# A change to a kernel

A Trainium2 kernel in raw Bass. Each change is traced through the code before it is run; then its result is given, and at the end why.

## The inputs

From the reference program:

~~~python
D_MODEL = 1024
BATCH = 1
SEQ = 256
DEPTH = 2
HEAD_DIM = 64
A_HEADS = D_MODEL // 256
B_HEADS = D_MODEL // 256
C_HEADS = D_MODEL // 128
A_WIDTH = A_HEADS * HEAD_DIM
B_WIDTH = B_HEADS * HEAD_DIM
C_WIDTH = C_HEADS * HEAD_DIM
D_MIX = A_WIDTH + B_WIDTH + C_WIDTH
CHUNK = 128
LN_EPS = 1e-5
RW_DECAY_LORA = 64
RW_A_LORA = 64
RW_GATE_LORA = 128
GN_EPS = 64e-5
C_KV_GROUPS = 2
C_Q_PER_GROUP = C_HEADS // C_KV_GROUPS
C_KV_WIDTH = C_KV_GROUPS * HEAD_DIM
CMP_BLOCK = 32
CMP_STRIDE = 16
CMP_HIDDEN = 2 * HEAD_DIM
SLC_BLOCK = 64
SLC_TOPK = 16
WINDOW = 512
Q_BLOCK = 128
NEG_INF = -1e30
FORCE = 1e4
ROPE_THETA = 500000.0
ROPE_DIM = HEAD_DIM // 4
D_FF = 2816
N_EXPERTS = 8
TOP_K = 2
PLE_DIM = 256
RMS_EPS = 1e-6
N_DENSE = (DEPTH + 1) // 2
N_MOE = DEPTH // 2
A_SIZES = (A_WIDTH, A_WIDTH)
B_SIZES = (B_WIDTH, B_WIDTH, B_WIDTH, RW_DECAY_LORA, RW_A_LORA, RW_GATE_LORA)
C_SIZES = (C_WIDTH,) + (C_KV_WIDTH,) * 6 + (3 * C_HEADS,)
A_COLS = 2 * A_WIDTH
N_MIXERS = 4
def setup_inputs(seed=0):
    out = dict(first_inputs(seed))
    for name, value in second_inputs(seed + 1).items():
        if name != "x":
            out[name + "_2"] = value
    return out
def setup_inputs(seed=0):
    import zlib
    import numpy as np
    out = dict(_drawn_inputs(seed))
    spreads = {}
    factors = {'router_b': 2.801,
     'ada_b_2': 3.617,
     'fox_fb_2': 28.376,
     'pool_scale_2': 3.31,
     'ret_gn_g_2': 3.85,
     'conv_b_2': 8.0,
     'conv_ln_g_2': 3.672,
     'conv_ln_b_2': 42.986}
    for name, (base, spread) in spreads.items():
        noise = np.random.default_rng([zlib.crc32(name.encode()), seed]).standard_normal(out[name].shape)
        drawn = base * np.exp(spread * noise) if base else spread * noise
        out[name] = __import__('jax').numpy.asarray(drawn.astype(out[name].dtype))
    for name, factor in factors.items():
        out[name] = (out[name] * factor).astype(out[name].dtype)
    return out
~~~

## The kernel

This version passes the check below. Parts that the changes do not touch are left out, as marked.

~~~python
import contextlib
import math
import numpy as np
import concourse.bass as bass
from concourse import mybir
from concourse.mybir import EngineType
F32 = mybir.dt.float32
I32 = mybir.dt.int32
ALU = mybir.AluOpType
ACT = mybir.ActivationFunctionType
AXX = mybir.AxisListType.X
WORKERS = (EngineType.PE, EngineType.Activation, EngineType.DVE)
P = 128
SEQ, D = 256, 1024
NT = SEQ // P
KD = D // P
HD = 64
FF = 2816
FB = FF // P
# ... lines 20 to 22 left out
NSLOT = 11
NWALK = 4
COLS = SLOT // KD
# ... lines 26 to 39 left out
class Queue:
# ... lines 41 to 44 left out
        self.count, self.met, self.before, self.key = {}, {}, None, f"start_{self.name}"
        self.ins, self.unsignalled = None, False
    def part(self, stage):
        self.close()
        self.key = f"{stage}_{self.name}"
# ... lines 50 to 54 left out
    def wait_ge(self, *signals):
        self.close()
        if not self.book.counting:
            for s in signals:
                self.until(*self.book.value[s])
# ... lines 60 to 62 left out
    def __call__(self, op, *args, **kw):
        self.close()
        if self.ordered and self.before is not None:
# ... lines 66 to 69 left out
    def then_inc(self, signal):
        assert self.unsignalled
        self.unsignalled = False
        n = self.count[self.key] = self.count.get(self.key, 0) + 1
        if not self.book.counting:
            self.ins.then_inc(self.book.sem(self.key), 1)
            assert signal is None or self.book.value[signal] == (self.key, n), signal
        elif signal is not None:
            assert signal not in self.book.value, signal
            self.book.value[signal] = (self.key, n)
        self.before = (self.key, n)
# ... lines 81 to 90 left out
        self.met, self.before = {}, None
# ... lines 92 to 106 left out
def spread(ap, axis, n):
    ap = ap.unsqueeze(axis)
    shape = list(ap.shape)
    shape[axis] = n
    return ap.to_broadcast(shape)
# ... lines 112 to 121 left out
    both, one, two = {}, {}, {}
# ... lines 123 to 159 left out
    both, one, two = const_arrays()
# ... lines 161 to 172 left out
def build(nc, d):
    V, S, T, G = nc.vector, nc.scalar, nc.tensor, nc.gpsimd
# ... lines 175 to 184 left out
    xt_flat = sb("transposed", KD * SEQ)
    xt = xt_flat.rearrange("p (k t) -> p k t", k=KD)
# ... lines 187 to 194 left out
    mods = sb("modulation", 2 * 48 + 16 + KD)
# ... lines 196 to 200 left out
    ps = nc.alloc_psum_tensor("ps", [P, 8, 512], F32)[:, :, :]
    cact, gains = mods[:, 112:112 + KD], mods[:, 96:112]
# ... lines 203 to 224 left out
    PLE_UP_SLOT, PLEG = 0, [1, 2, 3]
    FINAL_SLOT = 4
    SMALL2_SLOT, WIN2, WOUT2 = 3, [0, 1, 2, 0, 1, 2, 0], [1, 2, 0]
    def s1(name):
        at, n = small1[name]
        return slot(SMALL_SLOT)[:, at:at + n]
    def r1(name):
        at, n = rows1[name]
        return slot(ROWS_SLOT)[:, at:at + n]
    def s2(name):
        at, n = small2[name]
        return slot(SMALL2_SLOT)[:, at:at + n]
    def mm(out, stationary, moving, start=True, stop=True):
        return pe(T.matmul, out, stationary, moving, start=start, stop=stop)
    def turn(b, col, src):
        return pe(T.transpose, ps[:, b, col:col + P], src, C("ident"))
    def bank(b, **split):
        return ps[:, b, :].rearrange(f"p ({' '.join(split)} t) -> p {' '.join(split)} t", **split)
    HALVES, PLE_PARTS = ((0, 512), (512, 512)), ((0, COLS), (COLS, COLS), (2 * COLS, D - 2 * COLS))
    def act_squares(s, parts=HALVES, ready="{s}.h{i}{e}"):
        act.part("norm")
        act(S.activation, stat[:, 14:15], stat[:, 13:14], ACT.Sqrt)
        for i in range(NT):
            sums = stat[:, 16 + 4 * i:20 + 4 * i]
            for e, (at, n) in enumerate(parts):
                act.wait_ge(ready.format(s=s, i=i, e=e, n=2 * e + i))
                act(S.activation, xn[:, i, at:at + n], h[:, i, at:at + n], ACT.Square, scale=D ** -0.5,
                    accum_out=sums[:, e:e + 1])
                if e < len(parts) - 1:
                    act.then_inc(f"{s}.square{i}{e}")
            act.wait_ge(f"{s}.sum{i}")
            act(S.activation, stat[:, i:i + 1], sums[:, 0:1], ACT.Sqrt, bias=sums[:, len(parts) - 1:len(parts)]).then_inc(f"{s}.root{i}")
    def dve_sums(s, i, parts=HALVES):
        dve.part("norm")
        sums = stat[:, 16 + 4 * i:20 + 4 * i]
        dve.wait_ge(f"{s}.square{i}{len(parts) - 2}")
        if len(parts) == 3:
            dve(V.tensor_tensor, sums[:, 0:1], sums[:, 0:1], sums[:, 1:2], ALU.add)
        dve(V.tensor_scalar, sums[:, 0:1], sums[:, 0:1], 1e-6, None, ALU.add).then_inc(f"{s}.sum{i}")
    def dve_norm(s, parts=HALVES):
        for i in range(NT):
            dve_sums(s, i, parts)
            dve.wait_ge(f"{s}.root{i}")
            dve(V.reciprocal, stat[:, i:i + 1], stat[:, i:i + 1])
            dve(V.tensor_scalar, diag[:, i, :], C("ident"), stat[:, i:i + 1], None, ALU.mult).then_inc(f"{s}.diag{i}")
    def dve_natural(s):
        dve.part("norm")
        for i in range(NT):
            dve(V.tensor_scalar, xn[:, i, :], h[:, i, :], stat[:, i:i + 1], None, ALU.mult)
        dve.then_inc(f"{s}.natural")
    def pe_turn_h(s):
        pe.part("turn")
        for i in range(NT):
            pe.wait_ge(f"{s}.diag{i}")
            for q in range(2):
# ... lines 280 to 295 stand in the diff
            for q in range(2):
                act.wait_ge(f"{s}.turned{i}{q}")
                act(S.copy, xt[:, 4 * q:4 * q + 4, i * P:(i + 1) * P], bank(2 * i + q, k=4))
            act.then_inc(f"{s}.xt{i}")
    def pe_win(s, t, i, where, width):
        pe.part("win")
        n = min(COLS, width - t * COLS)
        w = slot(where[t])[:, 0:KD * n].rearrange("p (k n) -> p k n", k=KD)
# ... lines 304 to 310 stand in the diff
    def act_z(s, t, i, z, width):
        act.part("win")
        n = min(COLS, width - t * COLS)
        act.wait_ge(f"{s}.proj{t}{i}")
        act(S.copy, z[:, i, t * COLS:t * COLS + n], ps[:, (2 * t + i) % 2, 0:n]).then_inc(f"{s}.z{t}{i}")
    def pe_wout(s, turned, where):
        pe.part("wout")
        for c in range(3):
            w = slot(where[c])
            pe.wait_ge(f"{s}.wout{c}")
            for i in range(NT):
                if c == 0:
                    pe.wait_ge(f"{turned}.xt{i}")
                for q in range(2):
                    for k in range(3 * c, min(3 * c + 3, KD)):
                        mm(ps[:, 4 + 2 * i + q, :], xt[:, k, i * P:(i + 1) * P],
                           w[:, (k - 3 * c) * D + q * 512:(k - 3 * c) * D + (q + 1) * 512], k == 0, k == KD - 1)
                    if c == 2:
                        pe.then_inc(f"{s}.out{i}{q}")
            if c < 2:
                pe.then_inc(f"{s}.used{c}")
    def dve_add_residual(i, q, src):
        dve(V.tensor_tensor, h[:, i, q * 512:(q + 1) * 512], h[:, i, q * 512:(q + 1) * 512], src, ALU.add)
    def dve_gated_add(which, i, q, src):
        tmp = xn[:, i, q * 512:(q + 1) * 512]
        dve(V.tensor_tensor, tmp, src, gates2[:, which, q * 512:(q + 1) * 512], ALU.mult)
        dve_add_residual(i, q, tmp)
    def dve_head_norm(x, n, width, eps, tmp, st, s):
        s1_, s2_ = st[:, 0:n], st[:, 8:8 + n]
        dve(V.tensor_reduce, s1_, x, AXX, ALU.add)
        dve(V.tensor_scalar, s1_, s1_, 1.0 / width, None, ALU.mult)
        dve(V.tensor_tensor, x, x, spread(s1_, 2, width), ALU.subtract)
        dve(V.tensor_tensor, tmp, x, x, ALU.mult)
        dve(V.tensor_reduce, s2_, tmp, AXX, ALU.add)
        dve(V.tensor_scalar, s2_, s2_, 1.0 / width, eps, ALU.mult, ALU.add).then_inc(f"{s}.variance")
    def act_root(ap, n, s):
        act.wait_ge(f"{s}.variance")
        act(S.activation, ap[:, 0:n], ap[:, 0:n], ACT.Sqrt).then_inc(f"{s}.root")
    def dve_head_scale(x, n, width, st, s):
        s2_ = st[:, 8:8 + n]
        dve.wait_ge(f"{s}.root")
        dve(V.reciprocal, s2_, s2_)
        dve(V.tensor_tensor, x, x, spread(s2_, 2, width), ALU.mult)
    ROPE_WORK = [work[:, 20740 + 200 * e:20940 + 200 * e] for e in range(2)]
    def rope_buffers(e):
        w, n = Carve(ROPE_WORK[e]), (8, 32)[e]
        return w(NT), w(NT, n), w(NT, n), n
    def dve_rope_angles(e):
        posf, a, k, n = rope_buffers(e)
        dve.part("rope")
        dve(V.tensor_copy, posf, posi[:, NT * e:NT * e + NT])
        dve(V.tensor_tensor, a, spread(posf, 2, n), spread(C(("inv1", "inv2")[e]), 1, NT), ALU.mult)
        magic = 1.5 * 2 ** 23
        dve(V.tensor_scalar, k, a, 1.0 / (2 * math.pi), magic, ALU.mult, ALU.add)
        dve(V.tensor_scalar, k, k, magic, None, ALU.subtract)
# ... lines 366 to 377 left out
    def dve_rope_turn(e):
# ... lines 379 to 381 left out
        dve(V.tensor_scalar, k, k, -1.0, math.pi / 2, ALU.mult, ALU.add).then_inc(f"rope.turned{e}")
    def act_rope_cos(e):
        _, _, k, _ = rope_buffers(e)
        act.part("rope")
        act.wait_ge(f"rope.turned{e}")
# ... lines 387 to 411 left out
    def pe_weights_turn(pr, flat, g, b, s):
        for e, (m, st) in enumerate(flat[g:g + 4]):
            turn(b, e * P, pr[:, m, st * P:(st + 1) * P])
        pe.then_inc(f"{s}.weights{g // 4}")
    def act_weights_copy(pt, g, b, s):
        act.wait_ge(f"{s}.weights{g // 4}")
        act(S.copy, pt[:, g:g + 4, :], bank(b, a=4)).then_inc(f"{s}.pt{g // 4}")
# ... lines 419 to 504 left out
    def pe_at_turn_q(l, i, what):
# ... lines 506 to 509 left out
        for j in range(4):
            turn(6 + i, j * P, at_q[:, i, j * P:(j + 1) * P])
        pe.then_inc(f"at.{what}{l}{i}")
    def act_at_q(l, i, what):
# ... lines 514 to 516 left out
        act(S.mul, dst[:, i], bank(6 + i, j=4), HD ** -0.5).then_inc(f"at.{what}T{l}{i}")
# ... lines 518 to 528 left out
    def pe_at_turn_k(l):
        pe.part("at")
        pe.wait_ge(f"at.krotated{l}", f"at.rawT{l}1")
        for ty in range(2):
            for i in range(NT):
                turn(6, (2 * ty + i) * P, z1[:, i, ZC + 768 + 256 * ty:ZC + 896 + 256 * ty])
        pe.then_inc(f"at.k{l}")
    def act_at_k(l):
        act.part("at")
        act.wait_ge(f"at.k{l}")
        act(S.copy, at_kT, bank(6, a=2)).then_inc(f"at.kT{l}")
# ... lines 540 to 548 left out
    def pe_at_turn_pairs(l, i):
        pe.part("at")
        pe.wait_ge(f"at.pairs{l}", f"at.rotT{l}{i}")
        for a in range(4):
            turn(6 + i, a * P, at_dup[:, i, a].rearrange("p b d -> p (b d)"))
        pe.then_inc(f"at.turned{l}{i}")
    def act_at_pairs(l, i):
        act.part("at")
        act.wait_ge(f"at.turned{l}{i}")
        src = bank(6 + i, a=4)
# ... lines 559 to 634 left out
    def pe_at_cmp_turn(l):
        pe.part("at")
        pe.wait_ge(f"at.cw{l}")
        for e in range(4):
            turn(6, e * P, at_sc[:, 4 * e:4 * e + 4, :].rearrange("p m n -> p (m n)"))
        pe.then_inc(f"at.cturned{l}")
    def act_at_cmp_turn(l):
        act.part("at")
        act.wait_ge(f"at.cturned{l}")
        act(S.copy, at_pct, bank(6, a=4)).then_inc(f"at.pct{l}")
# ... lines 645 to 743 left out
    def pe_rw_turn_lo(l):
        pe.part("rw")
        pe.wait_ge(f"rw.lo{l}")
        for c in range(2):
            for i in range(NT):
                turn(2, (2 * c + i) * P, rw_lo[:, i, c * P:(c + 1) * P])
        pe.then_inc(f"rw.loturned{l}")
    def act_rw_lo_copy(l):
        act.part("rw")
        act.wait_ge(f"rw.loturned{l}")
        act(S.copy, rw_loT, bank(2, c=2)).then_inc(f"rw.loT{l}")
# ... lines 755 to 810 left out
    def act_rw_decays(l):
# ... lines 812 to 815 left out
        act(S.activation, rw_wn, cum, ACT.Exp, scale=-1.0)
# ... lines 817 to 830 left out
    def pe_rw_turn(l, e):
# ... lines 832 to 840 left out
        for pair in range(2):
            for i in range(NT):
                turn(b, (2 * pair + i) * P, src[:, i, pair * P:(pair + 1) * P])
        pe.then_inc(f"rw.turn{name}{l}")
    def act_rw_turn(l, e):
        act.part("rw")
        name, _, dst, b = RW_TURNS[e]
        act.wait_ge(f"rw.turn{name}{l}")
        act(S.copy, dst, bank(b, a=2, i=NT)).then_inc(f"rw.{name}T{l}")
# ... lines 850 to 873 left out
    def pe_rw_first(l):
        pe.part("rw")
        pe.wait_ge(f"rw.first{l}")
        for g in range(2):
            for e in range(4):
                turn(2 + g, e * P, rw_invT[:, 4 * g + e, :])
            pe.then_inc(f"rw.firstturn{l}{g}")
    def act_rw_first(l):
        act.part("rw")
        for g in range(2):
            act.wait_ge(f"rw.firstturn{l}{g}")
            act(S.copy, rw_inv[:, 4 * g:4 * g + 4, :], bank(2 + g, e=4)).then_inc(f"rw.inv{l}0{g}")
# ... lines 886 to 896 left out
    def act_rw_lx(l, n):
        act.part("rw")
        for g in range(2):
            act.wait_ge(f"rw.lx{l}{n}{g}")
            act(S.copy, rw_cx[:, 4 * g:4 * g + 4, :], bank(rw_banks(n)[0] + g, e=4)).then_inc(f"rw.cx{l}{n}{g}")
# ... lines 902 to 910 left out
    def dve_rw_inverse(l, n):
        dve.part("rw")
        for g in range(2):
            b = rw_banks(n)[1 - g]
            dve.wait_ge(f"rw.xlx{l}{n}{g}")
            for dst, at in ((rw_inv, b), (rw_invT, b + 1)):
                half = dst[:, 4 * g:4 * g + 4, :]
                dve(V.tensor_tensor, half, half, bank(at, e=4), ALU.subtract)
# ... lines 919 to 926 left out
    def dve_rw_hv(l):
        dve.part("rw")
        dve.wait_ge(f"rw.hv{l}")
        dve(V.tensor_copy, rw_n[:, :, 0:HD], bank(4, e=8))
# ... lines 931 to 940 left out
    def dve_rw_solve(l):
        dve.part("rw")
        for g in range(2):
            dve.wait_ge(f"rw.solved{l}{g}")
            dve(V.tensor_scalar, rw_u[:, 4 * g:4 * g + 4, :], bank(2 + g, e=4), -1.0, None, ALU.mult).then_inc(f"rw.u{l}{g}")
# ... lines 946 to 955 left out
    def dve_rw_inside(l):
        dve.part("rw")
        for g in range(2):
            src = bank(4 + g, e=4)
# ... lines 960 to 964 left out
    def pe_rw_turn_g(l):
        pe.part("rw")
        pe.wait_ge(f"rw.g{l}")
        for pair in range(2):
            for i in range(NT):
                turn(2, (2 * pair + i) * P, rw_gnat[:, i, pair * P:(pair + 1) * P])
        pe.then_inc(f"rw.gturned{l}")
    def act_rw_turn_g(l):
        act.part("rw")
        act.wait_ge(f"rw.gturned{l}")
        act(S.copy, rw_gT, bank(2, a=2)).then_inc(f"rw.gT{l}")
# ... lines 976 to 1052 left out
        dve(V.tensor_tensor, rw_gnat, rw_r, rw_k2, ALU.mult)
        dve(V.tensor_tensor, rw_gnat, rw_gnat, spread(r1("r_k"), 1, NT), ALU.mult)
        dve(V.tensor_reduce, rw_ss, per_head(rw_gnat), AXX, ALU.add)
        for i in range(NT):
            dve(V.tensor_tensor, rw_t2[:, i, :].rearrange("p (h d) -> p h d", h=4),
                rw_v[:, i, :].rearrange("p (h d) -> p h d", h=4), spread(rw_ss[:, 4 * i:4 * i + 4], 2, HD), ALU.mult)
    def dve_rw_finish(l):
        dve.part("rw")
        dve_head_scale(per_head(rw_y), 8, HD, rw_st, f"rw{l}")
        dve(V.tensor_tensor, rw_y, rw_y, spread(r1("gn_g"), 1, NT), ALU.mult)
        dve(V.tensor_tensor, rw_y, rw_y, spread(r1("gn_b"), 1, NT), ALU.add)
        dve(V.tensor_tensor, rw_y, rw_y, rw_t2, ALU.add)
        dve.wait_ge(f"rw.gg{l}")
        dve(V.tensor_tensor, xn[:, :, 256:512], rw_y, rw_gg, ALU.mult).then_inc(f"rw.out{l}")
    fw = Carve(zbuf)
    ff_silu, ff_hid = fw(2, SEQ), fw(2, SEQ)
    HALF_W = KD * COLS // 2
    ada_half = [[fw(HALF_W), fw(HALF_W)], [fw(HALF_W), xn_flat[:, 0:HALF_W]]]
    ada_sum = xn_flat[:, HALF_W:HALF_W + COLS]
    def pe_ff_up(s, j, turned):
        w = slot(j % NSLOT)
        pe.part("ff")
        pe.wait_ge(f"{s}.block{j}")
        if j > 1:
            pe.wait_ge(f"{s}.hid{j - 2}")
        for half in range(2):
            for k in range(KD):
                mm(ps[:, 2 * half + j % 2, 0:SEQ], w[:, half * D + k * P:half * D + (k + 1) * P], xt[:, k, :], k == 0, k == KD - 1)
        if turned is not None:
            pe.wait_ge(f"{s}.adasum{turned}")
            for g in range(3):
                mm(ps[:, 2 + j % 2, SEQ + g:SEQ + g + 1], ada_sum[:, g * P:(g + 1) * P], C("ones")[:, 0:1])
        pe.then_inc(f"{s}.up{j}")
    def act_ff_silu(s, j):
        act.part("ff")
        act.wait_ge(f"{s}.up{j}")
        if j > 1:
            act.wait_ge(f"{s}.hid{j - 2}")
        act(S.activation, ff_silu[:, j % 2, :], ps[:, j % 2, 0:SEQ], ACT.Silu).then_inc(f"{s}.silu{j}")
    def dve_ff_hid(s, j):
        dve.part("ff")
        dve.wait_ge(f"{s}.silu{j}")
        if j > 1:
            dve.wait_ge(f"{s}.down{j - 2}")
        dve(V.tensor_tensor, ff_hid[:, j % 2, :], ff_silu[:, j % 2, :], ps[:, 2 + j % 2, 0:SEQ], ALU.mult).then_inc(f"{s}.hid{j}")
    def pe_ff_down(s, j):
        w = slot(j % NSLOT)
        pe.part("ff")
        pe.wait_ge(f"{s}.hid{j}")
        for i in range(NT):
            for q in range(2):
                mm(ps[:, 4 + 2 * i + q, :], ff_hid[:, j % 2, i * P:(i + 1) * P], w[:, 2 * D + q * 512:2 * D + (q + 1) * 512],
                   j == 0, j == FB - 1)
                if j == FB - 1:
                    pe.then_inc(f"{s}.out{i}{q}")
# ... lines 1108 to 1114 stand in the diff
                n = j - 2
                if ada is not None and 0 <= n - 2 < ADA_TILES:
                    pe.wait_ge(f"{s}.mod{n - 2}")
                pe_ff_up(s, j + 1, n if ada is not None and 0 <= n < ADA_TILES else None)
            pe_ff_down(s, j)
    def act_ff(s, ada):
        act_ff_silu(s, 0)
        for j in range(FB):
            if j + 1 < FB:
                act_ff_silu(s, j + 1)
            if ada is not None and j < ADA_TILES:
# ... lines 1126 to 1132 stand in the diff
            act.load(ada_half[n % 2][part], d["ada"][ada][n][:, part * HALF_W:(part + 1) * HALF_W], f"ada{n % 2}", f"{s}.ada{n}")
    def dve_ada_sum(s, n):
        dve.part("ada")
        dve.wait_ge(f"{s}.ada{n}")
        if n:
            dve.wait_ge(f"{s}.up{n + 2}")
        for k in range(KD):
            row = ada_half[n % 2][k // 4].rearrange("p (k n) -> p k n", k=4)[:, k % 4, :]
            if k == 0:
                dve(V.tensor_scalar, ada_sum, row, cact[:, 0:1], None, ALU.mult)
            else:
                dve(V.scalar_tensor_tensor, out=ada_sum, in0=row, scalar=cact[:, k:k + 1], in1=ada_sum, op0=ALU.mult, op1=ALU.add)
        dve.then_inc(f"{s}.adasum{n}")
    def dve_ff(s, ada):
        dve_ff_hid(s, 0)
        for j in range(FB):
            if j + 1 < FB:
                dve_ff_hid(s, j + 1)
                n = j - 2
                if ada is not None and 0 <= n < ADA_TILES:
                    dve.part("ada")
                    dve(V.tensor_copy, mods[:, 48 * ada + 3 * n:48 * ada + 3 * n + 3],
                        ps[:, 2 + (j + 1) % 2, SEQ:SEQ + 3]).then_inc(f"{s}.mod{n}")
            if ada is not None and 1 <= j <= ADA_TILES:
                dve_ada_sum(s, j - 1)
    def sp_ff(s, tiles, first, slot_free):
        for j in range(FB):
            if j < NSLOT:
                sp.wait_ge(*slot_free[j])
            else:
                sp.wait_ge(f"{s}.down{j - NSLOT}")
            sp.load(slot(j % NSLOT), tiles[first + j], f"slot{j % NSLOT}", f"{s}.block{j}")
    lw = Carve(route_mem)
    ro_L, ro_ex, ro_sel, ro_pos, ro_gate = lw(NT, NE), lw(NT, NE), lw(NT, NE), lw(NE + 1, NT), lw(NE + 1, NT)
    ww = Carve(zbuf)
    ro_gt, ro_eq = ww(NE, NE), ww(NE, NE)
    ro_sm = stat[:, 48:48 + NT]
    def pe_route():
        pe.part("route")
        router = column(1, "router").rearrange("p (k e) -> p k e", k=KD)
        pe.wait_ge("ffn1.xt1", "ffn1.natural")
        for i in range(NT):
            for k in range(KD):
                mm(ps[:, 4, NE * i:NE * i + NE], xt[:, k, i * P:(i + 1) * P], router[:, k, :], k == 0, k == KD - 1)
        pe.then_inc("route.logits")
        pe.wait_ge("route.selected")
        mm(ps[:, 5, 0:NE], C("tri"), ro_sel[:, 0, :])
        mm(ps[:, 5, NE:2 * NE], C("tri"), ro_sel[:, 1, :], True, False)
        mm(ps[:, 5, NE:2 * NE], C("ones"), ro_sel[:, 0, :], False, True)
        mm(ps[:, 5, 2 * NE:3 * NE], C("ones"), ro_sel[:, 0, :], True, False)
        mm(ps[:, 5, 2 * NE:3 * NE], C("ones"), ro_sel[:, 1, :], False, True)
        pe.then_inc("route.counts")
    def dve_route():
        dve.part("route")
        dve.wait_ge("route.logits")
# ... lines 1188 to 1192 left out
            dve(V.tensor_tensor, ro_eq, ro_eq, C("before").rearrange("p (e j) -> p e j", e=NE), ALU.mult)
# ... lines 1194 to 1224 left out
    mo_xg, mo_y = fw(KD, P), fw(D)
# ... lines 1226 to 1240 left out
    def pe_mo_gather(e):
# ... lines 1242 to 1245 left out
        for k in range(KD):
# ... lines 1247 to 1249 left out
    def dve_mo_xg(e):
        dve.part("mo")
        dve.wait_ge(f"mo.gathered{e}")
        for q in range(2):
            dve(V.tensor_tensor, mo_xg[:, 4 * q:4 * q + 4, :], bank(4 + q, k=4),
                spread(column(1, "g_ffn")[:, 4 * q:4 * q + 4], 2, P), ALU.mult)
        dve.then_inc(f"mo.xg{e}")
    def pe_mo_up(n):
# ... lines 1258 to 1267 left out
        for half in range(2):
            for k in range(KD):
                mm(ps[:, j % 2, half * P:(half + 1) * P], w[:, half * D + k * P:half * D + (k + 1) * P], mo_xg[:, k, :], k == 0, k == KD - 1)
# ... lines 1271 to 1304 left out
    def pe_mo_pick_turn(e):
# ... lines 1306 to 1309 left out
        for i in range(NT):
            turn(6, i * P, mo_pickg[:, i, :])
# ... lines 1312 to 1376 left out
    def dve_spread_gates():
# ... lines 1378 to 1380 left out
        for n in range(4):
            i, e0 = divmod(n, 2)
            V.wait_ge(book.sem("all_spread"), n + 1)
            V.tensor_copy(al_gate[:, 4 * e0:4 * e0 + 4, i * P:(i + 1) * P], bank(n, e=4)).then_inc(book.sem("all_gate"), 1)
        V.wait_ge(book.sem("all_gate"), 4)
    def pe_all_up(turn, j):
        w = slot(j)
        landed, n = book.value[f"moe.block{j}"]
        T.wait_ge(book.sem(landed), turn * 16 + n)
        if j > 1:
            T.wait_ge(book.sem("all_hid"), turn * NSLOT + j - 1)
        for half in range(2):
            for k in range(KD):
                t = T.matmul(ps[:, 2 * half + j % 2, 0:SEQ], w[:, half * D + k * P:half * D + (k + 1) * P], xt[:, k, :],
                             start=k == 0, stop=k == KD - 1)
        t.then_inc(book.sem("all_up"), 1)
    def pe_all_down(turn, j):
        w = slot(j)
        T.wait_ge(book.sem("all_hid"), turn * NSLOT + j + 1)
# ... lines 1400 to 1404 left out
    def act_all_silu(turn, j):
        S.wait_ge(book.sem("all_up"), turn * NSLOT + j + 1)
        if j > 1:
            S.wait_ge(book.sem("all_hid"), turn * NSLOT + j - 1)
        S.activation(al_silu[:, j % 2, :], ps[:, j % 2, 0:SEQ], ACT.Silu).then_inc(book.sem("all_silu"), 1)
    def dve_all_hid(turn, e, j):
        V.wait_ge(book.sem("all_silu"), turn * NSLOT + j + 1)
        V.tensor_tensor(al_silu[:, j % 2, :], al_silu[:, j % 2, :], al_gate[:, e, :], ALU.mult).then_inc(book.sem("all_weighted"), 1)
        V.wait_ge(book.sem("all_weighted"), turn * NSLOT + j + 1)
        if j > 1:
            V.wait_ge(book.sem("moe_freed"), turn * NSLOT + j - 1)
        V.tensor_tensor(al_hid[:, j % 2, :], al_silu[:, j % 2, :], ps[:, 2 + j % 2, 0:SEQ], ALU.mult).then_inc(book.sem("all_hid"), 1)
    def everywhere():
        pe_spread_gates()
        dve_spread_gates()
        with nc.Fori(0, NE, engines=WORKERS) as e, nc.Fori(0, FB // NSLOT, engines=WORKERS) as c:
            turn = e * (FB // NSLOT) + c
            pe_all_up(turn, 0)
            for j in range(NSLOT):
                if j + 1 < NSLOT:
                    pe_all_up(turn, j + 1)
                pe_all_down(turn, j)
                act_all_silu(turn, j)
                dve_all_hid(turn, e, j)
# ... lines 1429 to 1438 left out
    pl_pT = slot(PLE_UP_SLOT)[:, 2 * D:2 * D + 2 * SEQ].rearrange("p (k t) -> p k t", k=2)
    def ple_columns(n):
        c, i = divmod(n, 2)
        return c, i, c * COLS, min(COLS, D - c * COLS)
    def pe_ple(l):
        s = f"ple{l}"
        pe.part("ple")
        pe.wait_ge(f"{s}.up_w")
        for n in range(6):
            c, i, at, width = ple_columns(n)
            w = slot(PLEG[c])[:, 0:KD * width].rearrange("p (k n) -> p k n", k=KD)
            if i == 0:
                pe.wait_ge(f"{s}.gate_w{c}")
            if c == 0:
                pe.wait_ge(f"{s}.xt{i}")
            if n > 1:
                pe.wait_ge(f"{s}.mul{n - 2}")
            for k in range(KD):
                mm(ps[:, 4 + n % 2, 0:width], xt[:, k, i * P:(i + 1) * P], w[:, k, :], k == 0, k == KD - 1)
            pe.then_inc(f"{s}.gate{n}")
            for k in range(2):
                mm(ps[:, 6 + n % 2, 0:width], pl_pT[:, k, i * P:(i + 1) * P], slot(PLE_UP_SLOT)[:, k * D + at:k * D + at + width],
                   k == 0, k == 1)
            pe.then_inc(f"{s}.up{n}")
    def act_ple(l):
        s = f"ple{l}"
        act.part("ple")
        for n in range(6):
            _, i, _, width = ple_columns(n)
            act.wait_ge(f"{s}.gate{n}")
            if n > 1:
                act.wait_ge(f"{s}.add{n - 2}")
            act(S.activation, pl_sg[:, i, 0:width], ps[:, 4 + n % 2, 0:width], ACT.Sigmoid).then_inc(f"{s}.sig{n}")
    def dve_ple(l):
        s = f"ple{l}"
        dve.part("ple")
        for n in range(6):
            _, i, at, width = ple_columns(n)
            dve.wait_ge(f"{s}.sig{n}", f"{s}.up{n}")
            dve(V.tensor_tensor, pl_sg[:, i, 0:width], pl_sg[:, i, 0:width], ps[:, 6 + n % 2, 0:width], ALU.mult).then_inc(f"{s}.mul{n}")
            dve(V.tensor_tensor, h[:, i, at:at + width], h[:, i, at:at + width], pl_sg[:, i, 0:width], ALU.add).then_inc(f"{s}.add{n}")
    def sp_ple(l, free):
        s = f"ple{l}"
        sp.wait_ge(*free[PLE_UP_SLOT])
        sp.load(slot(PLE_UP_SLOT)[:, 0:2 * D + 2 * SEQ], d["ple_proj"][l], f"slot{PLE_UP_SLOT}", f"{s}.up_w")
        for c in range(3):
            n = KD * min(COLS, D - c * COLS)
            sp.wait_ge(*free[PLEG[c]])
            sp.load(slot(PLEG[c])[:, 0:n], d["ple_gate"][l, c, :, 0:n], f"slot{PLEG[c]}", f"{s}.gate_w{c}")
    ad_rep = Carve(work, 16000)(16, P)
    def dve_adapt(l):
        dve.part("adapt")
        mod = mods[:, 48 * l:48 * l + 48]
        dve.wait_ge(f"small2{l}")
        dve(V.tensor_tensor, mod, mod, s2("ada_b"), ALU.add)
# ... lines 1494 to 1500 stand in the diff
        for g, at in enumerate((16, 40)):
            dve(V.tensor_copy, ad_rep[:, 8 * g:8 * g + 8, :], spread(mod[:, at:at + 8], 2, P))
        dve.then_inc(f"adapt{l}.rep")
    def pe_adapt(l):
        pe.part("adapt")
        pe.wait_ge(f"adapt{l}.rep")
        for q in range(4):
            for e in range(4):
                mm(ps[:, 4 + q, e * P:(e + 1) * P], ad_rep[:, 4 * q + e, :], C("ident"))
            pe.then_inc(f"adapt{l}.spread{q}")
    def act_adapt(l):
        act.part("adapt")
        for q in range(4):
            act.wait_ge(f"adapt{l}.spread{q}")
            act(S.copy, gates_flat[:, 512 * q:512 * q + 512], ps[:, 4 + q, :])
        act.then_inc(f"adapt{l}.gates")
    w_ = Carve(work[:, 0:2800])
    cf_gl, cf_padded, cf_acc, cf_y, cf_t1 = w_(NT, 256), w_(2, CONVW - 1 + SEQ), w_(2, SEQ), w_(NT, 256), w_(NT, 256)
    def act_cf_gate(l):
        act.part("cf")
        act.wait_ge(f"mixb{l}.z11")
        act(S.activation, cf_gl, z2[:, :, 256:512], ACT.Sigmoid).then_inc(f"cf.gate{l}")
    def dve_cf_gate(l):
        dve.part("cf")
        dve.wait_ge(f"cf.gate{l}")
        dve(V.tensor_tensor, cf_gl, cf_gl, z2[:, :, 0:256], ALU.mult).then_inc(f"cf.gl{l}")
        dve(V.memset, cf_padded[:, :, 0:CONVW - 1], 0.0).then_inc(f"cf.pad{l}")
    def pe_cf_turn(l):
        pe.part("cf")
        pe.wait_ge(f"cf.gl{l}")
        for a in range(2):
            for i in range(NT):
                turn(2, (2 * a + i) * P, cf_gl[:, i, a * P:(a + 1) * P])
        pe.then_inc(f"cf.turned{l}")
    def act_cf_turn(l):
        act.part("cf")
        act.wait_ge(f"cf.turned{l}", f"cf.pad{l}")
        act(S.copy, cf_padded[:, :, CONVW - 1:], bank(2, a=2)).then_inc(f"cf.padded{l}")
    def dve_cf_conv(l, j0, j1):
        dve.part("cf")
        dve.wait_ge(f"cf.padded{l}")
        cw = s2("conv_w").rearrange("p (a j) -> p a j", a=2)
        for j in range(j0, j1):
            for a in range(2):
                if j == 0:
                    dve(V.tensor_scalar, cf_acc[:, a, :], cf_padded[:, a, 0:SEQ], cw[:, a, 0:1], s2("conv_b")[:, a:a + 1],
                        ALU.mult, ALU.add)
                else:
                    dve(V.scalar_tensor_tensor, out=cf_acc[:, a, :], in0=cf_padded[:, a, j:j + SEQ], scalar=cw[:, a, j:j + 1],
                        in1=cf_acc[:, a, :], op0=ALU.mult, op1=ALU.add)
        if j1 == CONVW:
            dve.then_inc(f"cf.conv{l}")
    def pe_cf_back(l):
        pe.part("cf")
        pe.wait_ge(f"cf.conv{l}")
        for i in range(NT):
            for a in range(2):
                turn(2, (2 * i + a) * P, cf_acc[:, a, i * P:(i + 1) * P])
        pe.then_inc(f"cf.back{l}")
    def dve_cf_norm(l):
        dve.part("cf")
        dve.wait_ge(f"cf.back{l}")
        dve(V.tensor_copy, cf_y, bank(2, i=2)).then_inc(f"cf.y{l}")
# ... lines 1564 to 1567 left out
    def dve_cf_scale(l):
        dve.part("cf")
        dve_head_scale(cf_y, NT, 256, stats(2), f"cf{l}")
        dve(V.tensor_tensor, cf_y, cf_y, spread(s2("ln_g"), 1, NT), ALU.mult)
        dve(V.tensor_tensor, cf_y, cf_y, spread(s2("ln_b"), 1, NT), ALU.add).then_inc(f"cf.normed{l}")
# ... lines 1573 to 1580 left out
    def pe_fx_turn(l, which):
        pe.part("fx")
        pe.wait_ge(f"mixb{l}.z21", f"adapt{l}.gates")
        for pair in range(2):
            for i in range(NT):
                at = 512 + 256 * which + pair * P
                turn(3 + which, (2 * pair + i) * P, z2[:, i, at:at + P])
        pe.then_inc(f"fx.turned{l}{which}")
    def act_fx_turn(l, which):
        act.part("fx")
        act.wait_ge(f"fx.turned{l}{which}")
        src = bank(3 + which, a=2, i=NT)
# ... lines 1593 to 1596 left out
    def dve_fx_logit(l):
        dve.part("fx")
        dve.wait_ge(f"mixb{l}.z31")
        dve(V.tensor_tensor, fx_lf, z2[:, :, 1280:1284], spread(s2("fb"), 1, NT), ALU.add)
        dve(V.tensor_scalar, fx_cq, fx_lf, -1.0, None, ALU.mult)
        dve(V.tensor_tensor, fx_e1, fx_lf, fx_cq, ALU.max).then_inc(f"fx.abs{l}")
    def act_fx_exp(l):
        act.part("fx")
        act.wait_ge(f"fx.abs{l}")
        act(S.activation, fx_e1, fx_e1, ACT.Exp, scale=-1.0).then_inc(f"fx.exp{l}")
# ... lines 1607 to 1635 left out
    def dve_fx_sums(l):
# ... lines 1637 to 1639 left out
        for pair in range(2):
            dve.wait_ge(f"fx.sums{l}{pair}")
            dve(V.tensor_copy, fx_ck[:, 2 * pair:2 * pair + 2, :], bank(4 - pair, a=2)).then_inc(f"fx.ck{l}{pair}")
# ... lines 1643 to 1690 left out
    def pe_po_pool(l):
        pe.part("po")
        band = C("band").rearrange("p (g n) -> p g n", g=4)
        pe.wait_ge(f"mixb{l}.z41", f"adapt{l}.gates", "const2")
# ... lines 1695 to 1701 left out
    def act_po(l):
        act.part("po")
        act.wait_ge(f"po.pooled{l}")
        act(S.copy, po_dT, bank(5, a=2)).then_inc(f"po.dT{l}")
    def pe_po_mix(l):
        pe.part("po")
        pw = s2("pool_w").rearrange("p (a d) -> p a d", a=2)
# ... lines 1709 to 1715 left out
    def dve_po(l):
        dve.part("po")
        dve.wait_ge(f"po.mixed{l}")
        for par in range(2):
            for i in range(NT):
                dve(V.tensor_tensor, xn[:, i, 256:512].rearrange("p (a b d) -> p a b d", a=2, b=2)[:, :, par, :],
                    ps[:, (5, 2)[par], i * P:(i + 1) * P].rearrange("p (a d) -> p a d", a=2),
                    s2("pool_scale").rearrange("p (a b d) -> p a b d", a=2, b=2)[:, :, par, :], ALU.mult)
# ... lines 1724 to 1728 left out
    def dve_re_rotate(l, which):
        dve.part("re")
        dve.wait_ge(f"mixb{l}.z51", "rope.ready1")
        at = 1540 + 256 * which
        dve_rotate(heads(re_qk[:, which], 4), heads(z2[:, :, at:at + 256], 4), 4, 32, cos2, sin2, re_tmp).then_inc(f"re.rotated{l}{which}")
    def pe_re_turn(l, which):
        pe.part("re")
        pe.wait_ge(f"re.rotated{l}{which}", f"adapt{l}.gates")
        for pair in range(2):
            for i in range(NT):
                turn(6 + which, (2 * pair + i) * P, re_qk[:, which, i, pair * P:(pair + 1) * P])
        pe.then_inc(f"re.turned{l}{which}")
    def act_re_turn(l, which):
        act.part("re")
        act.wait_ge(f"re.turned{l}{which}")
        act(S.copy, (re_qT, re_kT)[which], bank(6 + which, a=2)).then_inc(f"re.T{l}{which}")
# ... lines 1745 to 1759 left out
    def pe_re_values(l):
        pe.part("re")
        pe.wait_ge(f"re.masked{l}3", f"mixb{l}.z61")
# ... lines 1763 to 1768 left out
    def dve_re_norm(l):
        dve.part("re")
        dve.wait_ge(f"re.values{l}")
        dve(V.tensor_copy, re_o, bank(6, i=2))
        dve_head_norm(per_head(re_o), 8, HD, 1e-6, per_head(re_t1), stats(1), f"re{l}")
    def act_re_gate(l):
        act.part("re")
        act.wait_ge(f"mixb{l}.z61", f"re.rotated{l}1")
# ... lines 1777 to 1780 left out
    def dve_re_out(l):
        dve.part("re")
        dve_head_scale(per_head(re_o), 8, HD, stats(1), f"re{l}")
        dve(V.tensor_tensor, re_o, re_o, spread(s2("gn_g"), 1, NT), ALU.mult)
        dve.wait_ge(f"re.gate{l}")
        dve(V.tensor_tensor, xn[:, :, 512:768], re_o, re_gate, ALU.mult).then_inc(f"re.out{l}")
    def pe_turn_mixed(s, outs):
        pe.part("turn")
        pe.wait_ge(*outs)
        for i in range(NT):
            for q in range(2):
                for k in range(4):
                    turn(2 * i + q, k * P, xn[:, i, (4 * q + k) * P:(4 * q + k + 1) * P])
                pe.then_inc(f"{s}.turned{i}{q}")
# ... lines 1795 to 1798 left out
    def dve_residual(s, after, which=None):
        dve.part("residual")
        for i in range(NT):
            for q in range(2):
                dve.wait_ge(f"{s}.out{i}{q}")
                if which is None:
# ... lines 1805 to 1969 left out
    def dve_mixers1(l):
# ... lines 1971 to 1976 left out
        dve_scale_xt(s, column(l, "g_mix"))
# ... lines 1978 to 2046 left out
        dve_scale_xt(f"ffn{l}", column(l, "g_ffn"))
        if l == 1:
            dve_natural("ffn1")
    def sp_mixers1(l, free):
        s = f"mix{l}"
        def win(t):
            n = KD * min(COLS, DIN1 - t * COLS)
# ... lines 2054 to 2069 left out
            sp.wait_ge(f"{s}.proj{t - 2}1")
            win(t)
        for tag, where, t in (("kc", KC_SLOT, 6), ("vc", VC_SLOT, 7)):
            sp.wait_ge(f"{s}.proj{t}1")
            sp.load(slot(where)[:, 0:2048], d[f"{tag}_w1"][l], f"slot{where}", f"{tag}{l}")
        for c, freed in enumerate((f"at.kc{l}", f"at.vc{l}", f"{s}.used0")):
            sp.wait_ge(freed)
            sp.load(slot(WOUT1[c]), d["w_out"][l, c], f"slot{WOUT1[c]}", f"{s}.wout{c}")
    def slots_after_mixers1(l):
        done = (*outs1(l), "rope.ready1")
        return [(f"mix{l}.out11",), (f"mix{l}.used1",), (f"rw.out{l}",), (*outs1(l), f"at.blocks{l}")] + [done] * 7
    def pe_mixers2(l):
        s = f"mixb{l}"
        def win(t, i):
            pe_win(s, t, i, WIN2, DIN2)
        pe_turn_h(s)
        win(0, 0)
        win(0, 1)
        win(1, 0)
        win(1, 1)
        pe_adapt(l)
        win(2, 0)
        pe_cf_turn(l)
        win(2, 1)
        win(3, 0)
        pe_fx_turn(l, 0)
        pe_fx_turn(l, 1)
        win(3, 1)
        win(4, 0)
        win(4, 1)
        pe_po_pool(l)
        win(5, 0)
        pe_fx_sums(l)
        pe_cf_back(l)
        win(5, 1)
        pe_fx_scores(l, 0, 0)
        pe_fx_scores(l, 0, 1)
        pe_po_mix(l)
        win(6, 0)
        pe_fx_weights(l, 0)
        win(6, 1)
        pe_re_turn(l, 0)
        pe_re_turn(l, 1)
        pe_fx_values(l, 0)
        for hh in range(4):
            pe_re_scores(l, hh)
        pe_fx_scores(l, 1, 0)
        pe_fx_scores(l, 1, 1)
        pe_re_values(l)
        pe_fx_weights(l, 1)
        pe_fx_values(l, 1)
        pe_turn_mixed(f"outb{l}", outs2(l))
        pe_wout(s, f"outb{l}", WOUT2)
        pe_turn_h(f"ffnb{l}")
    def act_mixers2(l):
# ... lines 2125 to 2131 stand in the diff
        act_adapt(l)
        act_cf_gate(l)
        z(2, 0)
        act_cf_turn(l)
        z(2, 1)
        z(3, 0)
        act_fx_turn(l, 0)
        act_fx_turn(l, 1)
        z(3, 1)
        act_fx_exp(l)
        act_fx_log(l)
        z(4, 0)
        z(4, 1)
        act_po(l)
        z(5, 0)
        z(5, 1)
        act_cf_root(l)
        act_fx_softmax(l, 0)
        z(6, 0)
        act_fx_weights(l, 0)
        z(6, 1)
        act_re_turn(l, 0)
        act_re_turn(l, 1)
        act_cf_out(l)
        act_re_gate(l)
        act_fx_softmax(l, 1)
        act_fx_weights(l, 1)
# ... lines 2159 to 2170 stand in the diff
        dve_fx_logit(l)
        dve_fx_plus(l)
        dve_fx_forget(l)
        dve_cf_conv(l, 24, CONVW)
        dve_fx_sums(l)
        dve_cf_norm(l)
        dve_fx_mask(l, 0)
        dve_cf_scale(l)
        dve_po(l)
        dve_fx_sum(l, 0)
        dve_re_rotate(l, 0)
        dve_re_rotate(l, 1)
        dve_fx_out(l, 0)
        for hh in range(4):
            dve_re_mask(l, hh)
        dve_fx_mask(l, 1)
        dve_re_norm(l)
        dve_fx_sum(l, 1)
        dve_fx_out(l, 1)
# ... lines 2190 to 2196 stand in the diff
            n = KD * min(COLS, DIN2 - t * COLS)
            sp.load(slot(WIN2[t])[:, 0:n], d["w_in2"][l, t, :, 0:n], f"slot{WIN2[t]}", f"{s}.win{t}")
        n_rows = d["rows2"].shape[1]
        sp.wait_ge(*free[SMALL2_SLOT])
        sp.load(slot(SMALL2_SLOT)[:, 0:n_small2], d["small2"][l], f"slot{SMALL2_SLOT}", f"small2{l}.columns")
        sp.load(slot(SMALL2_SLOT)[:, n_small2:n_small2 + n_rows], d["rows2"][l:l + 1].to_broadcast([P, n_rows]),
                f"slot{SMALL2_SLOT}", f"small2{l}")
        for t in range(3):
            sp.wait_ge(*free[t])
            win(t)
        for t in range(3, TILES2):
            sp.wait_ge(f"{s}.proj{t - 3}1")
            win(t)
        for c, t in enumerate((4, 5, 6)):
            sp.wait_ge(f"{s}.proj{t}1")
            sp.load(slot(WOUT2[c]), d["w_out2"][l, c], f"slot{WOUT2[c]}", f"{s}.wout{c}")
    def slots_after_mixers2(l):
        return [(f"mixb{l}.out11",), (f"mixb{l}.used0",), (f"mixb{l}.used1",)] + [outs2(l)] * 8
    def dve_final(s, parts, out, signal):
        dve.wait_ge(f"{s}.gain")
        for i in range(NT):
            dve_sums(s, i, parts)
            dve.part("final")
            dve.wait_ge(f"{s}.root{i}")
            dve(V.reciprocal, stat[:, i:i + 1], stat[:, i:i + 1])
            for q in range(2):
                at = slice(q * 512, (q + 1) * 512)
                dve(V.scalar_tensor_tensor, out=out[:, i, at], in0=h[:, i, at], scalar=stat[:, i:i + 1],
                    in1=slot(FINAL_SLOT)[:, at], op0=ALU.mult, op1=ALU.mult).then_inc(f"{signal}{i}{q}")
    def sp_final(s, n, free):
        sp.wait_ge(free)
        sp.load(slot(FINAL_SLOT)[:, 0:D], d["g_final"][n:n + 1].to_broadcast([P, D]), f"slot{FINAL_SLOT}", f"{s}.gain")
    def sp_program():
        sp.load(h, d["x"], "x", "x")
        sp.load(cols.rearrange("p l n -> p (l n)"), d["cols"].rearrange("p l n -> p (l n)"), "cols", "cols")
        sp_mixers1(0, [()] * 4)
        sp_ff("ffn0", d["ffn"], 0, slots_after_mixers1(0))
        after = [(f"ffn0.down{NSLOT + n}",) for n in range(NSLOT - 1)] + [("ffn0.out11",)]
        sp_ple(0, after)
        sp_mixers1(1, [("ple0.up5",), ("ple0.gate1",), ("ple0.gate3",), ("ple0.gate5",)])
        sp.wait_ge(*outs1(1))
        sp.load(cst[:, shared_width:width2], d["const2"], "const", "const2")
        sp_moe()
        after = [(f"mo.down{NE * FB - NSLOT + n}",) for n in range(NSLOT)]
        sp_ple(1, after)
        sp_final("final1", 0, after[FINAL_SLOT][0])
        sp_mixers2(0, [("ple1.up5",), ("ple1.gate1",), ("ple1.gate3",), ("ple1.gate5",)])
        sp_ff("ffnb0", d["ffn2"], 0, slots_after_mixers2(0))
        after = [(f"ffnb0.down{NSLOT + n}",) for n in range(NSLOT - 1)] + [("ffnb0.out11",)]
        sp_mixers2(1, after)
        sp_ff("ffnb1", d["ffn2"], FB, slots_after_mixers2(1))
        sp_final("final2", 1, f"ffnb1.down{NSLOT + FINAL_SLOT}")
        for i in range(NT):
            sp.wait_ge(f"final2.out{i}1")
            sp.load(d["out"][:, i, :], xn[:, i, :], "out", "stored")
# ... lines 2252 to 2261 left out
    def pe_second():
# ... lines 2263 to 2265 left out
        for l in range(2):
            pe_mixers2(l)
            pe_ff(f"ffnb{l}", 1 if l == 0 else None)
# ... lines 2269 to 2277 left out
    def act_second():
# ... lines 2279 to 2282 left out
        for l in range(2):
            act_mixers2(l)
            act_ff(f"ffnb{l}", 1 if l == 0 else None)
        act_squares("final2")
    def dve_first():
# ... lines 2288 to 2293 left out
        dve_scale_xt("ple0", column(0, "g_ple"))
# ... lines 2295 to 2298 left out
    def dve_second():
        dve.wait_ge("moe.done")
        dve_norm("ple1")
        dve_scale_xt("ple1", column(1, "g_ple"))
        dve_ple(1)
        dve_final("final1", PLE_PARTS, h, "mixb0.h")
        for l in range(2):
            dve_mixers2(l)
            dve_ff(f"ffnb{l}", 1 if l == 0 else None)
            dve_residual(f"ffnb{l}", "mixb1" if l == 0 else "final2", 1)
# ... lines 2309 to 2343 left out
def column_tiles(w, cols=COLS):
    L, _, n = w.shape
    t = -(-n // cols)
    out = np.zeros((L, t, P, KD * cols), np.float32)
    for c in range(t):
        m = min(cols, n - c * cols)
        out[:, c, :, 0:KD * m] = w[:, :, c * cols:c * cols + m].reshape(L, KD, P, m).transpose(0, 2, 1, 3).reshape(L, P, KD * m)
    return out
def row_tiles(w):
    L = w.shape[0]
    out = np.zeros((L, 3, P, 3, D), np.float32)
    blocks = w.reshape(L, KD, P, D)
    for k in range(KD):
        out[:, k // 3, :, k % 3] = blocks[:, k]
    return out.reshape(L, 3, P, 3 * D)
def ffn_tiles(w1, w3, w2):
    E = w1.shape[0]
    out = np.empty((E, FB, P, 3, D), np.float32)
    for e, w in enumerate((w1, w3)):
        out[:, :, :, e] = w.reshape(E, KD, P, FB, P).transpose(0, 3, 2, 1, 4).reshape(E, FB, P, D)
# ... lines 2364 to 2371 left out
def lay_out(a):
    both, one, two = const_arrays()
# ... lines 2374 to 2385 left out
    router = a["router_w"].reshape(1, KD, P, NE).transpose(0, 2, 1, 3).reshape(1, P, KD * NE)
# ... lines 2387 to 2438 left out
~~~

## The check

Each version is built for the chip and then run in the instruction-level simulator with its race detector on. The run must end, and the outputs must be finite and agree with the reference within bounds. A version can fail by a data race, a semaphore race, a deadlock, NaN or inf, wrong values, a read of memory that it has not written, or a refusal by the build. The simulator fills memory that was never written with NaN and refuses most reads of bytes that still belong to an earlier tile.

## Change 1, to the kernel above

~~~diff
--- before.py
+++ after.py
@@ -280,16 +280,37 @@
                 for k in range(4):
                     mm(ps[:, 2 * i + q, k * P:(k + 1) * P], h[:, i, (4 * q + k) * P:(4 * q + k + 1) * P], diag[:, i, :])
                 pe.then_inc(f"{s}.turned{i}{q}")
-    def dve_scale_xt(s, mult, add=None):
+    def dve_scale_xt(s, mult):
         dve.part("turn")
         for i in range(NT):
             for q in range(2):
-                out = xt[:, 4 * q:4 * q + 4, i * P:(i + 1) * P]
                 dve.wait_ge(f"{s}.turned{i}{q}")
-                dve(V.tensor_tensor, out, bank(2 * i + q, k=4), spread(mult[:, 4 * q:4 * q + 4], 2, P), ALU.mult)
-                if add is not None:
-                    dve(V.tensor_tensor, out, out, spread(add[:, 4 * q:4 * q + 4], 2, P), ALU.add)
+                dve(V.tensor_tensor, xt[:, 4 * q:4 * q + 4, i * P:(i + 1) * P], bank(2 * i + q, k=4),
+                    spread(mult[:, 4 * q:4 * q + 4], 2, P), ALU.mult)
             dve.then_inc(f"{s}.xt{i}")
+    def dve_modulate_xt(s, mult, add):
+        dve.part("turn")
+        for i in range(NT):
+            for q in range(2):
+                dve.wait_ge(f"{s}.turned{i}{q}")
+                for k in range(2):
+                    n = 4 * q + k
+                    dve(V.tensor_scalar, xt[:, n, i * P:(i + 1) * P], ps[:, 2 * i + q, k * P:(k + 1) * P], mult[:, n:n + 1],
+                        add[:, n:n + 1], ALU.mult, ALU.add)
+            dve.then_inc(f"{s}.xt{i}")
+    def act_modulate_xt(s, mult, add):
+        act.part("turn")
+        act.wait_ge(f"{s}.modulation")
+        for i in range(NT):
+            for q in range(2):
+                act.wait_ge(f"{s}.turned{i}{q}")
+                for k in range(2, 4):
+                    n = 4 * q + k
+                    act(S.activation, xt[:, n, i * P:(i + 1) * P], ps[:, 2 * i + q, k * P:(k + 1) * P], ACT.Identity,
+                        bias=add[:, n:n + 1], scale=mult[:, n:n + 1])
+            act.then_inc(f"{s}.xta{i}")
+    def xt_ready(s, i):
+        return (f"{s}.xt{i}", f"{s}.xta{i}") if s[:4] in ("mixb", "ffnb") else (f"{s}.xt{i}",)
     def act_copy_xt(s):
         act.part("turn")
         for i in range(NT):
@@ -304,7 +325,10 @@
         b = (2 * t + i) % 2
         if i == 0:
             pe.wait_ge(f"{s}.win{t}")
-        pe.wait_ge(f"{s}.z{t - 1}{i}" if t else f"{s}.xt{i}")
+        if t:
+            pe.wait_ge(f"{s}.z{t - 1}{i}")
+        else:
+            pe.wait_ge(*xt_ready(s, i))
         for k in range(KD):
             mm(ps[:, b, 0:n], xt[:, k, i * P:(i + 1) * P], w[:, k, :], k == 0, k == KD - 1)
         pe.then_inc(f"{s}.proj{t}{i}")
@@ -1108,7 +1132,7 @@
         if j < FB - 1:
             pe.then_inc(f"{s}.down{j}")
     def pe_ff(s, ada):
-        pe.wait_ge(f"{s}.xt1")
+        pe.wait_ge(*xt_ready(s, 1))
         pe_ff_up(s, 0, None)
         for j in range(FB):
             if j + 1 < FB:
@@ -1126,7 +1150,7 @@
                 act_ada_load(s, ada, j)
     def act_ada_load(s, ada, n):
         if n == 0:
-            act.wait_ge(f"{s}.xt1")
+            act.wait_ge(*xt_ready(s, 1))
         if n > 1:
             act.wait_ge(f"{s}.adasum{n - 2}")
         for part in range(2):
@@ -1494,7 +1518,7 @@
         for e, (at, name) in enumerate(((8, "g_mix"), (32, "g_ffn"))):
             o = gains[:, 8 * e:8 * e + 8]
             dve(V.tensor_scalar, o, mod[:, at:at + 8], 1.0, None, ALU.add)
-            dve(V.tensor_tensor, o, o, s2(name), ALU.mult)
+            dve(V.tensor_tensor, o, o, s2(name), ALU.mult).then_inc(f"{('mixb', 'ffnb')[e]}{l}.modulation")
     def dve_adapt_gates(l):
         dve.part("adapt")
         mod = mods[:, 48 * l:48 * l + 48]
@@ -2125,7 +2149,9 @@
         s = f"mixb{l}"
         def z(t, i):
             act_z(s, t, i, z2, DIN2)
+        mod = mods[:, 48 * l:48 * l + 48]
         act_squares(s)
+        act_modulate_xt(s, gains[:, 0:8], mod[:, 0:8])
         for t in range(2):
             z(t, 0)
             z(t, 1)
@@ -2159,12 +2185,13 @@
         act_re_root(l)
         act_copy_xt(f"outb{l}")
         act_squares(f"ffnb{l}")
+        act_modulate_xt(f"ffnb{l}", gains[:, 8:16], mod[:, 24:32])
     def dve_mixers2(l):
         s = f"mixb{l}"
         mod = mods[:, 48 * l:48 * l + 48]
         dve_adapt(l)
         dve_norm(s)
-        dve_scale_xt(s, gains[:, 0:8], mod[:, 0:8])
+        dve_modulate_xt(s, gains[:, 0:8], mod[:, 0:8])
         dve_adapt_gates(l)
         dve_cf_gate(l)
         dve_cf_conv(l, 0, 24)
@@ -2190,7 +2217,7 @@
         dve_re_out(l)
         dve_residual(s, f"ffnb{l}", 0)
         dve_norm(f"ffnb{l}")
-        dve_scale_xt(f"ffnb{l}", gains[:, 8:16], mod[:, 24:32])
+        dve_modulate_xt(f"ffnb{l}", gains[:, 8:16], mod[:, 24:32])
     def sp_mixers2(l, free):
         s = f"mixb{l}"
         def win(t):
~~~

### Trace

1. The diff, hunk by hunk.
- Hunk 1: `dve_scale_xt` loses `add`. New `dve_modulate_xt` (DVE, k = 0, 1) and `act_modulate_xt` (ACT, k = 2, 3) read `ps[:, 2*i+q, k*P:(k+1)*P]` and write `xt[:, 4q+k, i*P:(i+1)*P]`. New signals `{s}.xta{i}`, a wait on `{s}.modulation`, helper `xt_ready`.
- Hunk 2: `pe_win` at t = 0 waits on `xt_ready(s, i)`.
- Hunk 3: `pe_ff` waits on `xt_ready(s, 1)`.
- Hunk 4: `act_ada_load` at n = 0 waits on `xt_ready(s, 1)`.
- Hunk 5: `dve_adapt` signals `mixb{l}.modulation` and `ffnb{l}.modulation` after the `gains` multiply.
- Hunks 6, 7: `act_mixers2` calls `act_modulate_xt` after each `act_squares`.
- Hunks 7, 8: `dve_mixers2` calls `dve_modulate_xt` in place of `dve_scale_xt`.

2. Coverage and values. PE writes `mm(ps[:, 2 * i + q, k * P:(k + 1) * P], h[...(4 * q + k)...], diag[:, i, :])`.
- i=0, q=0, bank 0: DVE takes columns 0:256 into n = 0, 1; ACT takes 256:512 into n = 2, 3.
- i=0, q=1, bank 1: n = 4, 5 on DVE, n = 6, 7 on ACT.
- i=1, q=1, bank 3: the same n, tokens 128:256.
All eight blocks of `xt` are written once per i. Both engines compute in·mult[n] + add[n], as the old pair of instructions did. The arithmetic agrees.

3. Operand legality. `tensor_scalar` has one PSUM tensor input and two fp32 pointer scalars from `mods`. The Trainium skill, "PSUM — Partial Sum Buffer", allows VectorE one PSUM tensor input, pointer scalars not counted. Both scalars share a dtype. The activation takes `scale` and `bias` as [128, 1] SBUF operands, a form the Trainium skill, "ScalarE: Activation LUTs", describes, with identity present in every table set. Nothing here asks for a refusal.

4. Who writes `gains` and `mod` before ACT reads them? `dve_adapt` runs `dve(V.tensor_tensor, mod, mod, s2("ada_b"), ALU.add)`, then the two `gains` instructions per e. The signal sits on the last of these, and ACT begins with `act.wait_ge(f"{s}.modulation")`. For e = 0 it covers `gains[:, 0:8]`; for e = 1 `gains[:, 8:16]`. `mod` is written earlier on DVE; `Queue.__call__` tests `self.ordered and self.before`, but its body and the setting of `ordered` are left out. On the printed lines this read is guarded.

5. Overwrites of `gains` and `mods` in the next layer. `dve_adapt(1)` rewrites `gains` after `dve_ff("ffnb0")` and `dve_residual`. Those wait on `ffnb0.silu{j}` and `ffnb0.out{i}{q}`, which follow `pe_ff`, which waited on `ffnb0.xta1`. That signal comes after ACT's last read of `gains[:, 8:16]`, and the reads of `gains[:, 0:8]` precede `mixb0.xta1`. `dve_ff` writes `mods[:, 48:96]` during ffnb0 while ACT read `mods[:, 24:32]`: disjoint. Closed by `pe.wait_ge(*xt_ready(s, 1))`.

6. Deadlock? ACT order is `act_squares(s)`, then waits on `modulation` and `turned{i}{q}`. DVE order is `dve_adapt`, `dve_norm`, `dve_modulate_xt`. `modulation` needs only `small2{l}`. `turned` needs `diag{i}`, which needs `root{i}` from `act_squares`, already issued. `act_ada_load` waits on `ffnb0.xta1`, an ACT signal issued before `act_ff`. Every name exists: `xt_ready` adds `xta` only for `mixb` and `ffnb`, and both call `act_modulate_xt`; `"mix0"[:4]`, `"ffn0"[:4]` fall to the single signal; `pe_wout` uses `outb{l}.xt{i}` directly. The call site of `act_ada_load` for layer 0 of the second model is left out. No cycle appears.

7. Signal counts. `act.part("turn")` shares its key with `act_copy_xt`; `then_inc` counts per key and records `(key, n)` in the counting pass, one incrementing engine per key. `xta` values follow from that count. The `modulation` increments go on key `adapt` of DVE, counted the same way. Each wait is met by one engine's increasing count.

8. PE reusing the banks. `pe_win(mixb, 0, 0)` writes bank `(2*0+0) % 2 = 0` after `xt0` and `xta0`, which cover the reads of banks 0 and 1. `win(0, 1)` writes bank 1 after `xt1`, `xta1`. Banks 2 and 3 are written later still. `pe_ff_up(s, 0)` writes banks 0 and 2 after `xt1`, `xta1`. PE against the readers is ordered by the new waits.

9. Writes of `xt` by ACT against earlier readers. For mixb0 the earlier readers are `pe_ple(1)` matmuls; for ffnb, `pe_wout` matmuls; for mixb1, `pe_ff_up`. ACT waits on `turned{i}{q}`, attached to later matmuls on PE, and matmuls complete in program order. DVE and ACT write different n, so they share no bytes. This one closes.

10. DVE and ACT on one PSUM bank: is anything between them? Trip s = mixb0, i=0, q=0:
- PE: four matmuls into bank 0, `pe.then_inc("mixb0.turned00")`.
- DVE: `dve.wait_ge(f"{s}.turned{i}{q}")`, then reads `ps[:, 0, 0:128]` and `ps[:, 0, 128:256]`.
- ACT: `act.wait_ge(f"{s}.turned{i}{q}")`, then reads `ps[:, 0, 256:384]` and `ps[:, 0, 384:512]`.
Both reads span all 128 partitions, so all four quadrants of bank 0. ACT's other waits are `modulation` (signalled in `dve_adapt`, before `dve_norm`) and those in `act_squares`: `{s}.h{i}{e}`, signalled by DVE before `dve_adapt`, and `sum{i}`, signalled in `dve_norm`, all before any DVE read of bank 0. DVE's waits on ACT are `square` and `root`, all before ACT's reads. Before its reads of these banks ACT does not wait on the stage's `xt{i}`, and DVE never waits on `xta{i}`. No semaphore chain orders the two in either direction.

11. Timing of that pair. ACT finishes `act_squares` with `root1`; DVE then emits `diag1` and reaches its wait on `turned00` about two instructions later. ACT may start on bank 0 slightly ahead, but at i=1 both engines are released by `turned10` (bank 2) and `turned11` (bank 3), which come after `diag1`. The same holds for ffnb0, mixb1, ffnb1: sixteen unordered bank pairs in all. The Trainium skill, "PSUM — Partial Sum Buffer", states that two different engines on the same bank and quadrant collide, a ScalarE read with a VectorE read included, and with disjoint columns too; colliding readers get wrong data, and the guard has to be by bank and quadrant, not by address. In the old code only DVE read banks 0 to 3 here. The split by k inside a bank is therefore a PSUM bank conflict.

12. Weighing. Steps 2 to 9 close: values, operands, signals, bank reuse by PE and the `xt` writes are all guarded. Step 10 does not close. The missing order is a property of the printed waits and holds on every schedule, first at `mixb0`, bank 0, DVE columns 0:256 against ACT columns 256:512. The first model's code is unchanged in effect, so nothing should fail earlier. The remaining doubt is whether the detector counts a read against a read at disjoint columns; the Trainium skill does not say. The forecast is a data race by PSUM bank conflict between `dve_modulate_xt` and `act_modulate_xt`.

Verdict before the run: it fails with a data race (chance of passing: 24 in 100).

### Result

The version failed with a data race.

~~~text
PsumBankConflict: PSUM bank conflict (core 0): DVE READ(ps) and the earlier Activation READ(ps) both use PSUM bank 0, partitions 0-31, and nothing orders them: the earlier instruction is Activation instruction #507 and engine DVE is only synchronized with Activation instructions through #506.
Prior Instruction I-13315 : ACT Activation wait:S[norm_act]>=60 out=[dt.float32@transposed_set+512:[[2048, 128], [1, 128]]] in=[dt.float32@ps_set+256:[[4096, 128], [1, 128]], dt.float32@modulation_set+2:[[120, 128], [1, 1]], dt.float32@modulation_set+98:[[120, 128], [1, 1]], 0] func=ActivationFunctionType.Identity  update:S[turn_act]++1
Current Instruction I-14053 : DVE TensorScalarPtr wait:S[norm_dve]>=50 out=[dt.float32@transposed_set:[[2048, 128], [1, 128]]] in=[dt.float32@ps_set:[[4096, 128], [1, 128]], dt.float32@modulation_set+96:[[120, 128], [1, 1]], dt.float32@modulation_set:[[120, 128], [1, 1]]] op0=AluOpType.mult reverse0=False op1=AluOpType.add reverse1=False apply_transpose=False is_tensor_scalar_addr=False is_scalar_tensor_tensor=False is_tensor_tensor_scan=False negate_second_output=False  update:S[turn_dve]++1
~~~

## Trying a fix

Steps 10 and 11 found this fault. Activation instruction #507 reads `ps` at +256, bank 0, for n = 2. The DVE read at +0 of that bank is synchronized only through #506. The repair must give each engine whole banks, in both helpers, keeping the shared work.

~~~diff
--- before.py
+++ after.py
@@ -294,5 +294,5 @@
             for q in range(2):
                 dve.wait_ge(f"{s}.turned{i}{q}")
-                for k in range(2):
+                for k in range(4 * q):
                     n = 4 * q + k
                     dve(V.tensor_scalar, xt[:, n, i * P:(i + 1) * P], ps[:, 2 * i + q, k * P:(k + 1) * P], mult[:, n:n + 1],
@@ -303,10 +303,8 @@
         act.wait_ge(f"{s}.modulation")
         for i in range(NT):
-            for q in range(2):
-                act.wait_ge(f"{s}.turned{i}{q}")
-                for k in range(2, 4):
-                    n = 4 * q + k
-                    act(S.activation, xt[:, n, i * P:(i + 1) * P], ps[:, 2 * i + q, k * P:(k + 1) * P], ACT.Identity,
-                        bias=add[:, n:n + 1], scale=mult[:, n:n + 1])
+            act.wait_ge(f"{s}.turned{i}0")
+            for n in range(4):
+                act(S.activation, xt[:, n, i * P:(i + 1) * P], ps[:, 2 * i, n * P:(n + 1) * P], ACT.Identity,
+                    bias=add[:, n:n + 1], scale=mult[:, n:n + 1])
             act.then_inc(f"{s}.xta{i}")
     def xt_ready(s, i):
~~~

Activation now reads banks 0 and 2 for n = 0 to 3, and DVE reads banks 1 and 3 for n = 4 to 7, so the two share no bank and every block is still written once. DVE keeps all its `turned` waits, so its later writes still follow the PE reads. Each engine still issues four instructions per `i`, and the signals stay. The remaining risk is a second hazard in left-out lines. Chance of passing: 88 in 100.

The patched version passed the check.

The run confirms that no unordered bank pair remains for the check; the patched version was not run on a chip. The patch cures the fault: ACT takes banks 0 and 2, DVE banks 1 and 3, and both still share the scaling. It gives up only the split inside a bank. Whole banks were not the only cure: a semaphore that orders the two readers of each bank would also remove the conflict. DVE's wait on `turned{i}0` now precedes no read of its own, yet orders nothing that `turned{i}1` does not. No other place to mend shows.

## Why change 1 failed

The rule comes from the message and from the skill page cited in step 11: two engines on one bank and quadrant must be ordered, reads and disjoint columns included. Before the change, `dve_scale_xt` alone read these banks at this stage, so no second reader needed an order. By that page, on the failing version a chip would raise `PSUM_COLLISION` when the two reads overlap in time, and colliding readers mostly get wrong data (not run).

The trace in hindsight. Step 10 decided it and named the reported pair. Step 11 supplied the rule, and its count holds: 4 stages × 4 banks = 16.

Step 12 left open whether the detector counts two reads at disjoint columns. The page cited in step 11 gives the bank rule for such reads, and the message shows that the detector applies it.

Step 4 rested on the left-out body of `Queue.__call__`, and the patched version passed with those lines as they were. Step 6 calls a call site of `act_ada_load` left out, but the context of hunk 4 prints it in `act_ff`: `act_ada_load(s, ada, j)`. Its changed wait on `xt_ready(s, 1)` passed with the rest. The trace named no second fault, and the patched version showed none.

To carry over. When a PSUM evacuation is shared between VectorE and ScalarE, list the bank and quadrant each one reads. A split by columns inside one bank whose reads touch the same quadrant needs a semaphore between the two engines even when both only read, whereas a split by bank or by quadrant does not.
